# A change to a kernel

A Trainium2 kernel in Tile for eight cores. Each change is traced through the code before it is run; then its result is given, and at the end why.

## The inputs

From the reference program:

~~~python
D_MODEL = 1024
BATCH = 1
SEQ = 256
DEPTH = 2
N_RET_HEADS = 4
RET_QK_DIM = D_MODEL // N_RET_HEADS
RET_V_DIM = 2 * RET_QK_DIM
RET_QK_TOTAL = N_RET_HEADS * RET_QK_DIM
RET_V_TOTAL = N_RET_HEADS * RET_V_DIM
RET_IN_WIDTH = 2 * RET_QK_TOTAL + 2 * RET_V_TOTAL
RET_CHUNK = 128
ROPE_BASE = 10000.0
POOL_WINDOWS = (2, 4, 8, 16)
POOL_GROUPS = len(POOL_WINDOWS)
POOL_GROUP_WIDTH = D_MODEL // POOL_GROUPS
D_FF = ((8 * D_MODEL // 3 + 255) // 256) * 256
N_EXPERTS = 8
TOP_K = 2
D_FF_EXPERT = 7 * D_MODEL // 2
MOE_BLOCK = 256
N_MOD = 6
EPS = 1e-6
N_A = (DEPTH + 1) // 2
N_B = DEPTH // 2
kernel_name = 'hybrid_retention_pool_moe_adaln'
_drawn_inputs = setup_float32
def setup_float32(seed: int = 0) -> dict:
    key = jax.random.key(0)
    ks = jax.random.split(key, 24)
    f32 = jnp.float32
    nrm = lambda k, shape, s: jax.random.normal(k, shape, f32) * s
    D = D_MODEL
    return {
        'x': nrm(ks[0], (BATCH, SEQ, D), 1.0),
        'c': nrm(ks[1], (BATCH, D), 1.0),
        'ada_w': nrm(ks[2], (DEPTH, D, N_MOD * D), 0.5 * D ** -0.5),
        'ada_b': nrm(ks[3], (DEPTH, N_MOD * D), 0.01),
        'norm_gain': 1.0 + nrm(ks[4], (DEPTH, 2, D), 0.05),
        'ret_w_in': nrm(ks[5], (N_A, D, RET_IN_WIDTH), D ** -0.5),
        'ret_gn_gain': 1.0 + nrm(ks[6], (N_A, RET_V_TOTAL), 0.05),
        'ret_w_out': nrm(ks[7], (N_A, RET_V_TOTAL, D), RET_V_TOTAL ** -0.5),
        'ffn_w_gate': nrm(ks[8], (N_A, D, D_FF), D ** -0.5),
        'ffn_w_up': nrm(ks[9], (N_A, D, D_FF), D ** -0.5),
        'ffn_w_down': nrm(ks[10], (N_A, D_FF, D), D_FF ** -0.5),
        'pool_w': nrm(ks[11], (N_B, POOL_GROUPS, POOL_GROUP_WIDTH, POOL_GROUP_WIDTH), POOL_GROUP_WIDTH ** -0.5),
        'pool_b': nrm(ks[12], (N_B, POOL_GROUPS, POOL_GROUP_WIDTH), 0.01),
        'pool_scale': 1.0 + nrm(ks[13], (N_B, D), 0.1),
        'moe_router': nrm(ks[14], (N_B, D, N_EXPERTS), D ** -0.5),
        'moe_w_gate': nrm(ks[15], (N_B, N_EXPERTS, D, D_FF_EXPERT), D ** -0.5),
        'moe_w_up': nrm(ks[16], (N_B, N_EXPERTS, D, D_FF_EXPERT), D ** -0.5),
        'moe_w_down': nrm(ks[17], (N_B, N_EXPERTS, D_FF_EXPERT, D), D_FF_EXPERT ** -0.5),
        'final_norm_gain': 1.0 + nrm(ks[18], (D,), 0.05),
    }
def setup_float32(seed=0):
    import zlib
    import numpy as np
    out = dict(_drawn_inputs(seed))
    spreads = {}
    factors = {'ada_b': 3.062, 'ret_gn_gain': 5.315, 'pool_b': 23.048, 'pool_scale': 2.676}
    for name, (base, spread) in spreads.items():
        noise = np.random.default_rng([zlib.crc32(name.encode()), seed]).standard_normal(out[name].shape)
        drawn = base * np.exp(spread * noise) if base else spread * noise
        out[name] = __import__('jax').numpy.asarray(drawn.astype(out[name].dtype))
    for name, factor in factors.items():
        out[name] = (out[name] * factor).astype(out[name].dtype)
    return out
def setup_inputs():
    return {k: jnp.asarray(v).astype(jnp.bfloat16) for k, v in setup_float32(0).items()}
~~~

## The kernel

This version passes the check below. Parts that the changes do not touch are left out, as marked.

~~~python
import numpy as np
import ml_dtypes
import concourse.bass as bass
from concourse import mybir
A8 = ("core_a", "core_b", "hbm")
BF = mybir.dt.bfloat16
F32 = mybir.dt.float32
ALU = mybir.AluOpType
ACT = mybir.ActivationFunctionType
AX = mybir.AxisListType
G8 = [list(range(8))]
EPS = 1e-6
# ... lines 13 to 27 left out
def _consts():
    bf = ml_dtypes.bfloat16
    half = 128
    inv = 10000.0 ** (-np.arange(half, dtype=np.float64) / half)
    ang = inv[:, None] * np.arange(256)[None, :]
    cs = np.concatenate([np.cos(ang), np.cos(ang), np.sin(ang), np.sin(ang)], axis=1)
    ident = np.eye(128)
    lstrict = np.triu(np.ones((128, 128)), 1)
# ... lines 36 to 59 stand in the diff
    for h in range(4):
        lg = np.log1p(-(2.0 ** (-5.0 - h)))
        w = (2, 4, 8, 16)[h]
        for j in range(256):
            d = np.where(t >= j, np.exp(lg * np.maximum(t - j, 0)), 0.0) / 16.0
            dec[h, j % 128, j // 128] = d
            b = np.where((t >= j) & (t - j < w), 1.0 / np.minimum(t + 1.0, w), 0.0)
            b[j] -= 1.0
            band[h, j % 128, j // 128] = b
    oh = np.zeros((8, 128, 8))
    for k in range(8):
        oh[k, :, k] = 1.0
    f = lambda a: np.ascontiguousarray(a.astype(bf))
    return dict(a=f(shared_a), b=f(shared_b), c=f(shared_c), dec=f(dec), band=f(band),
                oh=np.ascontiguousarray(oh.astype(np.float32)))
def kernel(tc, ins, outs):
# ... lines 76 to 78 left out
def _kernel(tc, ins, outs):
    nc = tc.nc
    C = _consts()
    T = {k: nc.inline_tensor(v, name="cst_" + k) for k, v in C.items()}
    SYNC = mybir.DependencyInfo(mybir.DependencyClass.Sync, mybir.DependencyReason.DATA)
    with (tc.sbuf_pool(name="main", bufs=1) as P, tc.sbuf_pool(name="wts", bufs=18) as W,
# ... lines 85 to 87 left out
        def bank(dtype=F32):
            return PS.tile([128, 512 if dtype == F32 else 1024], dtype, tag="b", name="bk")
        def mm(out, l, r, start, stop):
            nc.tensor.matmul(out, lhsT=l, rhs=r, start=start, stop=stop)
        def tl(shape, dt, name, tag=None, bufs=None):
            if tag is None:
                return P.tile(shape, dt, name=name)
            return P.tile(shape, dt, tag=tag, bufs=bufs, name=name)
        def t1(shape, dt, name):
            return tl(shape, dt, name, "t1", 10)
        def t2(shape, dt, name):
            return tl(shape, dt, name, "t2", 4)
        def th(shape, dt, name):
            return tl(shape, dt, name, "thb", 6)
        V, A, G = nc.vector, nc.scalar, nc.gpsimd
        c8 = tl([8, 128], BF, "c8")
        A.dma_start(out=c8[:], in_=ins["c"].rearrange("o (a f) -> (o a) f", a=8))
        ident = tl([128, 128], BF, "ident")
        A.dma_start(out=ident[:], in_=T["a"][:, :])
        rows = tl([128, 128], BF, "rows")
        G.dma_start(out=rows[0:96], in_=ins["ada_b"].rearrange("l (m f) -> (l m) f", f=128))
        G.dma_start(out=rows[96:128], in_=ins["norm_gain"].rearrange("l j (s f) -> (l j s) f", f=128))
# ... lines 110 to 116 stand in the diff
                tc.add_manual_dep(i.ins, stream[-DEPTH].ins.name, SYNC, reason="stream depth")
            stream.append(i)
            return i
        def part_(t, o, n, **kw):
            v = t[:, o:o + n]
            return v.rearrange("p (a f) -> p a f", **kw) if kw else v
        def kload(dst, src, pieces):
            n = dst.shape[1]
            st = n // pieces
            for i in range(pieces):
                sload(dst[:, i * st:(i + 1) * st], src[:, i * st:(i + 1) * st])
        adv = [ins["ada_w"][l].rearrange("(kc p) f -> p kc f", p=128) for l in range(2)]
        B0 = blk()
        aA = part_(B0, 0, 2048, a=8)
        kload(aA, adv[0][:, :, bass.ds(pid * 256, 256)], 2)
        BX = blk()
        xf = part_(BX, 0, 2048, a=2)
        xsrc = ins["x"][0].rearrange("(c p) f -> p c f", p=128)
# ... lines 135 to 155 left out
        kload(wo, ins["ret_w_out"][0].rearrange("(c p) f -> p c f", p=128), 2)
        sload(xin[:], xsrc[:, :, bass.ds(pid * 128, 128)])
        B4, B5, B6 = blk(), blk(), blk()
        fg = part_(B4, 0, 2816, a=8)
        kload(fg, ins["ffn_w_gate"][0].rearrange("(kc p) f -> p kc f", p=128), 2)
        fu = part_(B5, 0, 2816, a=8)
        kload(fu, ins["ffn_w_up"][0].rearrange("(kc p) f -> p kc f", p=128), 2)
        BC, BD = blk(), blk()
        aC = part_(BC, 0, 4096, a=8)
        kload(aC, adv[1][:, :, bass.ds(pid * 768, 512)], 4)
        aD = part_(BD, 0, 2048, a=8)
        kload(aD, adv[1][:, :, bass.ds(pid * 768 + 512, 256)], 2)
        fd = part_(B6, 0, 3072, a=3)
        kload(fd[:, 0:2], ins["ffn_w_down"][0, 0:256].rearrange("(c p) f -> p c f", p=128), 2)
        sload(fd[0:96, 2], ins["ffn_w_down"][0, 256:352])
        pw = tl([128, 2, 128], BF, "pw")
        sload(pw[:], ins["pool_w"][0, 0].rearrange("(c p) f -> p c f", p=128))
        band = tl([128, 2, 256], BF, "band")
# ... lines 174 to 187 stand in the diff
        NG = 7
        moe_w = []
        def load_moe(g):
            tg, tu, td = (part_(blk(), 0, 4096, a=a) for a in (8, 8, 4))
            kload(tg, WG[:, :, g * 512:g * 512 + 512], 4)
            kload(tu, WU[:, :, g * 512:g * 512 + 512], 4)
            kload(td, WD[:, g * 4:g * 4 + 4, :], 4)
            moe_w.append((tg, tu, td))
# ... lines 196 to 198 left out
        G.dma_start(out=rows2[0:2], in_=ins["ret_gn_gain"].rearrange("o (b f) -> (o b) f", b=2))
        G.dma_start(out=rows2[2:3], in_=ins["pool_b"].rearrange("o g f -> (o g) f"))
        G.dma_start(out=rows2[3:4], in_=ins["pool_scale"][:, :])
        zz = tl([128, 512], BF, "zz")
        V.memset(zz[:], 0.0)
# ... lines 204 to 208 left out
        pidv = V.partition_id()
        slot0 = V.snap((pidv // 2) * 2)
# ... lines 211 to 213 left out
        def warm(n):
            for _ in range(n):
                mm(wm[:], zz[:, 0:128], zz[:], True, True)
        def table(f):
            A.activation(dmy[:], epst[:], f)
        def exchange(items, sems=1):
            outs_ = [it[0] for it in items]
            with tc.collective(replica_groups=G8, shared_outs=outs_, sems=sems) as cc:
                tot = [0] * sems
                dst = [[] for _ in range(sems)]
                for it in items:
                    d, s_, kind, pat = it[:4]
                    k = it[4] if len(it) > 4 else 0
                    tot[k] += cc.remote_dma_broadcast_einops(d, s_, remote_sem=cc.sems[k], **{kind: pat})
                    dst[k].append(d)
                for k in range(sems):
                    cc.wait_inc(cc.sems[k], tot[k], acquire=dst[k])
# ... lines 231 to 238 left out
        V.tensor_copy(out=ccol[:], in_=tp[:, 0:8])
        tp2 = bank(BF)
        nc.tensor.transpose(tp2[:, 0:128], rows[:], ident[:])
        cols = tl([128, 132], F32, "cols")
        V.tensor_copy(out=cols[:, 0:128], in_=tp2[:, 0:128])
        warm(2)
        mods = tl([128, 12, 8], F32, "mods")
        modf = mods[:].rearrange("p m s -> p (m s)")
        own = tl([128, 12], F32, "own")
        def mod_mm(ws, name):
            pm = bank()
            i = 0
            for w in ws:
                for b in range(w.shape[2] // 128):
                    for kc in range(8):
                        mm(pm[:, i:i + 1], w[:, kc, b * 128:b * 128 + 128], ccol[:, kc:kc + 1], kc == 0, kc == 7)
                    i += 1
            t = tl([128, i], F32, name)
            V.tensor_copy(out=t[:], in_=pm[:, 0:i])
            r = tl([128, 8, i], F32, name + "r")
            return t, r
        def mod_finish(r, c0, n):
            V.tensor_add(out=modf[:, c0:c0 + 8 * n], in0=r[:].rearrange("p r j -> p (r j)"), in1=cols[:, c0:c0 + 8 * n])
            m0, m1 = c0 // 8, c0 // 8 + n
            V.tensor_copy(out=own[:, m0:m1], in_=mods[:, m0:m1, bass.ds(pidv, 1)].rearrange("p m o -> p (m o)"))
        def acol(l, m, gi, name):
            a = tl([128, 8], F32, name)
            V.scalar_tensor_tensor(out=a[:], in0=mods[:, l * 6 + m], scalar=1.0,
                                   in1=cols[:, 96 + gi * 8:104 + gi * 8], op0=ALU.add, op1=ALU.mult)
            return a
        def pick(a, name):
            o = tl([128, 1], F32, name)
            V.tensor_copy(out=o[:], in_=a[:, bass.ds(pidv, 1)])
# ... lines 272 to 278 stand in the diff
        V.scalar_tensor_tensor(out=sqx[:, 1], in0=xf[:, 1], scalar=1.0, in1=xf[:, 1], op0=ALU.mult, op1=ALU.mult,
                               accum_out=ssq[:, 1:2])
        sdx = tl([128, 2], F32, "sdx")
# ... lines 282 to 305 stand in the diff
        m2 = t2([128, 2, 2, 256], BF, "m2")
        rq = t2([128, 2, 2, 256], BF, "rq")
        for z, (bb, w) in enumerate(((bq, wq), (bk_, wk))):
            for b in range(2):
                for kc in range(8):
                    mm(bb[:, b * 256:b * 256 + 256], w[:, kc, b * 128:b * 128 + 128], hn[:, kc, :], kc == 0, kc == 7)
            A.copy(out=qk[:, z].rearrange("p a f -> p (a f)"), in_=bb[:])
            V.tensor_mul(out=m1[:, z], in0=qk[:, z], in1=cs[:, 0:2])
# ... lines 314 to 316 left out
        vs = t1([128, 2, 256], BF, "vs")
        sg = t1([128, 2, 256], BF, "sg")
        pt = tl([128, 384], BF, "pt")
        for c, bb in enumerate((bv0, bv1)):
            for kc in range(8):
                mm(bb[:], hn[:, kc, c * 128:c * 128 + 128], wvg[:, kc, :], kc == 0, kc == 7)
            V.tensor_copy(out=vs[:, c], in_=bb[:, 0:256])
            A.activation(sg[:, c], bb[:, 256:512], ACT.Silu)
            if c == 0:
                bs = bank()
                for d in range(2):
                    mm(bs[:, 0:256], rq[:, 1, d, 0:128], rq[:, 0, d, :], d == 0, d == 1)
                for d in range(2):
# ... lines 330 to 345 stand in the diff
                  (mBr[:], mB[:], "repeat", "R p f -> S p R f", 1)], sems=2)
        tpx = bank(BF)
        nc.tensor.transpose(tpx[:, 0:4], rows2[:], ident[0:4, 0:4])
        V.tensor_copy(out=cols[:, 128:132], in_=tpx[:, 0:4])
        tp3 = bank(BF)
        for c in range(2):
# ... lines 352 to 366 stand in the diff
        gsd = tl([128, 2], F32, "gsd")
        A.activation(gsd[:], gva[:], ACT.Sqrt, bias=epst[:])
# ... lines 369 to 387 stand in the diff
            for bp in range(4):
                bb = bank()
                for b2 in range(2):
                    b = bp * 2 + b2
                    for i, (l, r) in enumerate(chunks):
                        mm(bb[:, b2 * 256:b2 * 256 + 256], l[:, b * 128:b * 128 + 128], r, i == 0, i == len(chunks) - 1)
                dst = part[:, bp * 2:bp * 2 + 2].rearrange("p a f -> p (a f)")
                if bp % 2 == 0:
                    V.tensor_copy(out=dst, in_=bb[:])
                else:
                    A.copy(out=dst, in_=bb[:])
            exchange([(rec[:], part[:], "rearrange", "R p S f -> S p R f")] + extra, sems=sems)
            if mid:
                mid()
            bb = bank()
# ... lines 403 to 436 stand in the diff
            for c in range(2):
# ... lines 438 to 447 stand in the diff
            V.tensor_reduce(out=sm[:], in_=sr[:].rearrange("p r f -> p f r"), axis=AX.X, op=ALU.add)
            sd = tl([128, 2], F32, "sd" + tag)
            A.activation(sd[:], sm[:], ACT.Sqrt, bias=epst[:], scale=1.0 / 1024)
            rs = tl([128, 2], F32, "rs" + tag)
            V.reciprocal(out=rs[:], in_=sd[:])
            return rs
        def row_bc(cols_, n, out, eng):
            bb = bank()
            for i in range(n):
                dg = th([128, 128], BF, "dg")
# ... lines 458 to 482 stand in the diff
        table(ACT.Sqrt)
        warm(1)
        st3 = {}
        def mid_f():
            mod_finish(mCr, 48, 6)
            a3 = acol(1, 1, 2, "a3")
            a4 = acol(1, 4, 3, "a4")
            a3o, a4o = pick(a3, "a3o"), pick(a4, "a4o")
            xa = t1([128, 256], F32, "x1a")
            V.tensor_scalar(out=xa[:], in0=x1[:], scalar1=a3o[:], scalar2=None, op0=ALU.mult)
            ga = tl([128, 1], F32, "ga3")
            V.tensor_mul(out=ga[:], in0=own[:, 5:6], in1=a3o[:])
            gs = tl([128, 1], F32, "gs")
            V.tensor_mul(out=gs[:], in0=own[:, 8:9], in1=cols[:, 131:132])
            gb = tl([128, 1], F32, "gb")
            V.tensor_mul(out=gb[:], in0=gs[:], in1=cols[:, 130:131])
            rwf = tl([128, 8], F32, "rwf")
            V.tensor_scalar(out=rwf[:], in0=rw[:], scalar1=a4o[:], scalar2=None, op0=ALU.mult)
            rws = tl([128, 8], F32, "rws")
            V.tensor_copy(out=rws[:], in_=rw[:])
            identf = tl([128, 128], F32, "identf")
            V.tensor_copy(out=identf[:], in_=ident[:])
            shb = th([128, 128], F32, "shb") if False else tl([128, 128], F32, "shb")
            V.tensor_copy(out=shb[:], in_=own[:, 9:10].broadcast_to([128, 128]))
            a4r = tl([128, 128], F32, "a4r")
            row_bc(a4o, 1, a4r[:], A.copy)
            gsr_ = tl([128, 128], F32, "gsr_")
            row_bc(gs, 1, gsr_[:], A.copy)
# ... lines 511 to 520 stand in the diff
        for c in range(2):
# ... lines 522 to 528 stand in the diff
                mm(bz[:, c * 128:c * 128 + 128], ur[:, bass.ds(slotp + kc, 1), c * 128:c * 128 + 128].rearrange("p o f -> p (o f)"),
                   pw[:, kc, :], kc == 0, kc == 1)
        rs3 = rstd_cols(sr, "n3")
        zt = th([128, 256], BF, "zt")
        V.tensor_scalar(out=zt[:, 0:128], in0=bz[:, 0:128], scalar1=rs3[:, 0:1], scalar2=None, op0=ALU.mult)
        A.activation(zt[:, 128:256], bz[:, 128:256], ACT.Copy, scale=rs3[:, 1:2])
        bf_ = bank()
        mm(bf_[:, 0:128], zt[:, 0:128], band[:, 0, 0:128], True, True)
        mm(bf_[:, 128:256], zt[:, 0:128], band[:, 0, 128:256], True, False)
        mm(bf_[:, 128:256], zt[:, 128:256], band[:, 1, 128:256], False, True)
        bt_ = bank()
        mm(bt_[:, 0:128], band[:, 0, 0:128], zt[:, 0:128], True, True)
        mm(bt_[:, 128:256], band[:, 0, 128:256], zt[:, 0:128], True, False)
        mm(bt_[:, 128:256], band[:, 1, 128:256], zt[:, 128:256], False, True)
        x3 = tl([128, 256], F32, "x3", "x", 3)
        V.tensor_add(out=x3[:], in0=bf_[:, 0:256], in1=x2b[:])
        x3t = t1([128, 2, 128], F32, "x3t")
        V.tensor_add(out=x3t[:].rearrange("p c f -> p (c f)"), in0=bt_[:, 0:256], in1=x2t[:])
        stt = tl([128, 26], F32, "stt")
        sq4 = th([128, 2, 128], BF, "sq4")
        for c in range(2):
            A.activation(sq4[:, c], x3t[:, c], ACT.Square, accum_out=stt[:, 16 + c:17 + c])
        bl = bank()
        for c in range(2):
            mm(bl[:, c * 8:c * 8 + 8], x3[:, c * 128:c * 128 + 128], st3["rwf"][:], True, True)
        mm(bl[:, 16:24], st3["shb"][:], st3["rws"][:], True, True)
        utx = t1([128, 4, 128], BF, "utx")
        for c in range(2):
            V.tensor_mul(out=utx[:, c], in0=x3t[:, c], in1=st3["a4r"][:])
        V.tensor_copy(out=stt[:, 0:16], in_=bl[:, 0:16])
        V.tensor_copy(out=stt[:, 18:26], in_=bl[:, 16:24])
        V.tensor_copy(out=utx[:, 2:4], in_=x3t[:])
        str_ = tl([128, 8, 26], F32, "str_")
        h4 = tl([128, 8, 2, 128], BF, "h4", "hn", 1)
        xr = tl([128, 2, 128], BF, "xr")
        exchange([(str_[:], stt[:], "repeat", "R p f -> S p R f", 0),
                  (h4[:], utx[:, 0:2], "repeat", "R p c f -> S p R c f", 1)]
# ... lines 566 to 572 stand in the diff
        A.activation(sd4[:], sm[:, 16:18], ACT.Sqrt, bias=epst[:], scale=1.0 / 1024)
        table(ACT.Silu)
        rs4 = tl([128, 2], F32, "rs4")
# ... lines 576 to 601 stand in the diff
            V.tensor_scalar(out=Gr[:, c], in0=iota, scalar1=posm[:, c:c + 1], scalar2=rs4[:, c:c + 1],
                            op0=ALU.is_equal, op1=ALU.mult)
        bh = [bank(), bank()]
        he = tl([128, 8, 128], BF, "he")
        for r in range(8):
            src = bh[r // 4][:, (r % 4) * 128:(r % 4) * 128 + 128]
            for c in range(2):
                mm(src, h4[:, r, c, :], Gr[:, c], c == 0, c == 1)
        for r in range(8):
            src = bh[r // 4][:, (r % 4) * 128:(r % 4) * 128 + 128]
            if r % 2 == 0:
                V.tensor_scalar(out=he[:, r], in0=src, scalar1=mods[:, 9, r:r + 1], scalar2=None, op0=ALU.add)
            else:
                A.activation(he[:, r], src, ACT.Identity, bias=mods[:, 9, r:r + 1])
        df = tl([128, 2], F32, "df")
        V.tensor_sub(out=df[:], in0=mx[:, :, 0], in1=mx[:, :, 1])
# ... lines 618 to 624 stand in the diff
        V.tensor_scalar(out=gt[:], in0=gt[:], scalar1=0.5, scalar2=None, op0=ALU.add)
        Gg = th([128, 2, 128], BF, "Gg")
        for c in range(2):
            V.tensor_scalar(out=Gg[:, c], in0=iota, scalar1=posm[:, c:c + 1], scalar2=gt[:, c:c + 1],
                            op0=ALU.is_equal, op1=ALU.mult)
# ... lines 630 to 637 stand in the diff
            for b in range(4):
                st_, sp_ = (g == 0 and b == 0), (g == NG - 1 and b == 3)
                mm(by0[:], ac[:, b * 128:b * 128 + 128], td[:, b, 0:512], st_, sp_)
                mm(by1[:], ac[:, b * 128:b * 128 + 128], td[:, b, 512:1024], st_, sp_)
        for g in range(NG):
            tg, tu, td = moe_w[g]
            bgt, but = bank(), bank()
            for bb, w in ((bgt, tg), (but, tu)):
                for b in range(4):
                    for kc in range(8):
                        mm(bb[:, b * 128:b * 128 + 128], w[:, kc, b * 128:b * 128 + 128], he[:, kc], kc == 0, kc == 7)
            sl = t2([128, 512], F32, "sl")
            A.activation(sl[:], bgt[:], ACT.Silu)
            ac = tl([128, 512], BF, "ac", "ac", 3)
            V.tensor_mul(out=ac[:], in0=sl[:], in1=but[:])
            acs.append(ac)
            if g > 0:
                down(g - 1)
            if g == 0:
                load_moe(6)
            if g == 1:
                btg = bank(BF)
                for c in range(2):
# ... lines 661 to 726 stand in the diff
~~~

## The check

Each version is built for the chip and then run in the instruction-level simulator with its race detector on. The run must end, and the outputs must be finite and agree with the reference within bounds. A version can fail by a data race, a semaphore race, a deadlock, NaN or inf, wrong values, a read of memory that it has not written, or a refusal by the build. The simulator fills memory that was never written with NaN and refuses most reads of bytes that still belong to an earlier tile. Tile gives a tile its slot at its first write; tiles of one tag take their slots in the order in which the code first writes them, while other ready work may be reordered; a deadlock over slots is found when the kernel is built.

## Change 1, to the kernel above

~~~diff
--- before.py
+++ after.py
@@ -36,24 +36,21 @@
     iota = np.tile(np.arange(128)[None, :], (128, 1))
     zsel = np.zeros((128, 240))
     for p in range(128):
-        zsel[p, 112 + p % 16] = 1.0
+        zsel[p, 112 + 4 * (p % 16)] = 1.0
     x3sel = np.zeros((128, 2, 64))
     for r in range(8):
         for a in range(16):
-            x3sel[r * 16 + a, r % 2, (r // 2) * 16 + a] = 1.0
+            x3sel[r * 16 + a, r % 2, a * 4 + r // 2] = 1.0
     x3w = np.zeros((128, 2, 192))
     x3w[:, :, 64:128] = x3sel
     qsum = np.zeros((128, 128))
     for p in range(128):
         for q in range(128):
-            if p // 64 == q // 64 and p % 16 == q % 16:
+            if p // 4 == q // 4:
                 qsum[p, q] = 1.0
     shared_a = np.concatenate([ident], axis=1)
     shared_b = cs
-    mq = np.zeros((128, 4, 128))
-    for p in range(128):
-        mq[:, (p % 64) // 16, p] = 1.0
-    shared_c = np.concatenate([lstrict, iota, zsel, x3w.reshape(128, 384), qsum, mq.reshape(128, 512)], axis=1)
+    shared_c = np.concatenate([lstrict, iota, zsel, x3w.reshape(128, 384), qsum], axis=1)
     t = np.arange(256)
     dec = np.zeros((4, 128, 2, 256))
     band = np.zeros((4, 128, 2, 256))
@@ -110,7 +107,7 @@
         pid = nc.sync.partition_id()
         hid = nc.sync.snap(pid // 2)
         stream = []
-        DEPTH = 4
+        DEPTH = 3
         def sload(out, in_):
             i = nc.sync.dma_start(out=out, in_=in_)
             if len(stream) >= DEPTH:
@@ -174,14 +171,12 @@
         sload(band[:], T["band"][bass.ds(hid, 1)].rearrange("o p c f -> (o p) c f"))
         rw = tl([128, 8], BF, "rw")
         sload(rw[:], ins["moe_router"][0])
-        cc_ = tl([128, 1520], BF, "cc_")
+        cc_ = tl([128, 1008], BF, "cc_")
         sload(cc_[:], T["c"][:, :])
         lstrict, iota = cc_[:, 0:128], cc_[:, 128:256]
         zsel, qsum = cc_[:, 256:496], cc_[:, 880:1008]
         x3w = cc_[:, 496:880].rearrange("p (h f) -> p h f", h=2)
-        mqs = cc_[:, 1008:1520].rearrange("p (q f) -> p q f", q=4)
-        oh = tl([128, 8], F32, "oh")
-        sload(oh[:], T["oh"][bass.ds(pid, 1)].rearrange("o p f -> (o p) f"))
+        qsf = tl([128, 128], F32, "qsf")
         WG = ins["moe_w_gate"][0, 0].rearrange("(kc p) f -> p kc f", p=128)
         WU = ins["moe_w_up"][0, 0].rearrange("(kc p) f -> p kc f", p=128)
         WD = ins["moe_w_down"][0, 0].rearrange("(b p) f -> p b f", p=128)
@@ -272,7 +267,7 @@
             return o
         mA, mAr = mod_mm([aA], "mA")
         exchange([(mAr[:], mA[:], "repeat", "R p f -> S p R f")])
-        warm(5)
+        warm(7)
         ssq = tl([128, 2], F32, "ssq")
         sqx = tl([128, 2, 1024], BF, "sqx", "hn", 1)
         A.activation(sqx[:, 0], xf[:, 0], ACT.Square, accum_out=ssq[:, 0:1])
@@ -282,24 +277,22 @@
         A.activation(sdx[:], ssq[:], ACT.Sqrt, bias=epst[:], scale=1.0 / 1024)
         rsx = tl([128, 2], F32, "rsx")
         V.reciprocal(out=rsx[:], in_=sdx[:])
-        A.activation(xf[:, 1], xf[:, 1], ACT.Copy, scale=rsx[:, 1:2])
-        V.tensor_scalar(out=xf[:, 0], in0=xf[:, 0], scalar1=rsx[:, 0:1], scalar2=None, op0=ALU.mult)
-        table(ACT.Silu)
-        tps = []
-        for kp in range(4):
-            bx_ = bank(BF)
-            tps.append(bx_)
-            for c in range(2):
-                for k2 in range(2):
-                    kc = kp * 2 + k2
-                    nc.tensor.transpose(bx_[:, k2 * 256 + c * 128:k2 * 256 + c * 128 + 128], xf[:, c, kc * 128:kc * 128 + 128], ident[:])
+        for c in range(2):
+            V.tensor_scalar(out=xf[:, c], in0=xf[:, c], scalar1=rsx[:, c:c + 1], scalar2=None, op0=ALU.mult)
+        tps = [bank(BF) for _ in range(4)]
+        for c in range(2):
+            for kc in range(8):
+                nc.tensor.transpose(tps[kc % 4][:, (kc // 4) * 256 + c * 128:(kc // 4) * 256 + c * 128 + 128], xf[:, c, kc * 128:kc * 128 + 128], ident[:])
         mod_finish(mAr, 0, 2)
         a1 = acol(0, 1, 0, "a1")
         hn = tl([128, 8, 256], BF, "hn1", "hn", 1)
-        for kp in range(4):
-            kc = kp * 2
-            V.tensor_scalar(out=hn[:, kc], in0=tps[kp][:, 0:256], scalar1=a1[:, kc:kc + 1], scalar2=modf[:, kc:kc + 1], op0=ALU.mult, op1=ALU.add)
-            A.activation(hn[:, kc + 1], tps[kp][:, 256:512], ACT.Identity, scale=a1[:, kc + 1:kc + 2], bias=modf[:, kc + 1:kc + 2])
+        for kc in range(8):
+            src = tps[kc % 4][:, (kc // 4) * 256:(kc // 4) * 256 + 256]
+            if kc % 2 == 0:
+                V.tensor_scalar(out=hn[:, kc], in0=src, scalar1=a1[:, kc:kc + 1], scalar2=modf[:, kc:kc + 1], op0=ALU.mult, op1=ALU.add)
+            else:
+                A.activation(hn[:, kc], src, ACT.Identity, scale=a1[:, kc:kc + 1], bias=modf[:, kc:kc + 1])
+        table(ACT.Silu)
         bq, bk_, bv0, bv1 = bank(), bank(), bank(), bank()
         qk = t2([128, 2, 2, 256], BF, "qk")
         m1 = t2([128, 2, 2, 256], BF, "m1")
@@ -330,16 +323,17 @@
                     mm(bs[:, 256:384], rq[:, 1, d, 128:256], rq[:, 0, d, 128:256], d == 0, d == 1)
                 V.tensor_mul(out=pt[:, 0:256], in0=bs[:, 0:256], in1=dec[:, 0])
                 V.tensor_mul(out=pt[:, 256:384], in0=bs[:, 256:384], in1=dec[:, 1, 128:256])
-        table(ACT.Sqrt)
-        bo = bank()
-        mm(bo[:, 0:256], pt[:, 0:128], vs[:, 0, :], True, True)
-        mm(bo[:, 256:512], pt[:, 128:256], vs[:, 0, :], True, False)
-        mm(bo[:, 256:512], pt[:, 256:384], vs[:, 1, :], False, True)
+        bo = [bank(), bank()]
+        mm(bo[0][:, 0:256], pt[:, 0:128], vs[:, 0, :], True, True)
+        mm(bo[1][:, 0:256], pt[:, 128:256], vs[:, 0, :], True, False)
+        mm(bo[1][:, 0:256], pt[:, 256:384], vs[:, 1, :], False, True)
         gst = tl([128, 4], F32, "gst")
         osq = t1([128, 2, 256], BF, "osq")
-        V.tensor_reduce(out=gst[:, 0:2], in_=bo[:].rearrange("p (c f) -> p c f", c=2), axis=AX.X, op=ALU.add)
-        for c in range(2):
-            A.activation(osq[:, c], bo[:, c * 256:c * 256 + 256], ACT.Square, accum_out=gst[:, 2 + c:3 + c])
+        for c in range(2):
+            V.tensor_reduce(out=gst[:, c:c + 1], in_=bo[c][:, 0:256], axis=AX.X, op=ALU.add)
+        for c in range(2):
+            A.activation(osq[:, c], bo[c][:, 0:256], ACT.Square, accum_out=gst[:, 2 + c:3 + c])
+        table(ACT.Sqrt)
         gsr = tl([128, 8, 4], F32, "gsr")
         mB, mBr = mod_mm([aB], "mB")
         exchange([(gsr[:], gst[:], "repeat", "R p f -> S p R f"),
@@ -352,15 +346,12 @@
             nc.tensor.transpose(tp3[:, c * 128:c * 128 + 128], xin[:, c, :], ident[:])
         x0 = tl([128, 256], F32, "x0", "x", 3)
         V.tensor_copy(out=x0[:], in_=tp3[:, 0:256])
-        warm(7)
-        gsp = tl([128, 2, 4], F32, "gsp")
+        warm(9)
         gsu = tl([128, 4], F32, "gsu")
-        V.tensor_copy(out=gsp[:], in_=gsr[:, bass.ds(slot0, 2), :])
-        V.tensor_add(out=gsu[:], in0=gsp[:, 0], in1=gsp[:, 1])
-        gmu = tl([128, 2], F32, "gmu")
-        V.tensor_scalar(out=gmu[:], in0=gsu[:, 0:2], scalar1=-1.0 / 512, scalar2=None, op0=ALU.mult)
+        V.tensor_add(out=gsu[:], in0=gsr[:, bass.ds(slot0, 1), :].rearrange("p o f -> p (o f)"),
+                     in1=gsr[:, bass.ds(slot0 + 1, 1), :].rearrange("p o f -> p (o f)"))
         gm2 = tl([128, 2], F32, "gm2")
-        V.tensor_mul(out=gm2[:], in0=gmu[:], in1=gmu[:])
+        V.scalar_tensor_tensor(out=gm2[:], in0=gsu[:, 0:2], scalar=1.0 / 512 / 512, in1=gsu[:, 0:2], op0=ALU.mult, op1=ALU.mult)
         gva = tl([128, 2], F32, "gva")
         V.scalar_tensor_tensor(out=gva[:], in0=gsu[:, 2:4], scalar=1.0 / 512, in1=gm2[:], op0=ALU.mult, op1=ALU.subtract)
         V.tensor_scalar(out=gva[:], in0=gva[:], scalar1=0.0, scalar2=None, op0=ALU.max)
@@ -369,19 +360,28 @@
         grs = tl([128, 2], F32, "grs")
         V.reciprocal(out=grs[:], in_=gsd[:])
         gnb = tl([128, 2], F32, "gnb")
-        V.tensor_mul(out=gnb[:], in0=gmu[:], in1=grs[:])
+        V.scalar_tensor_tensor(out=gnb[:], in0=gsu[:, 0:2], scalar=-1.0 / 512, in1=grs[:], op0=ALU.mult, op1=ALU.mult)
         on = t1([128, 2, 256], BF, "on")
         yt = t1([128, 2, 256], BF, "yt")
         y = t1([128, 2, 256], BF, "y")
-        A.activation(on[:, 1], bo[:, 256:512], ACT.Identity, scale=grs[:, 1:2], bias=gnb[:, 1:2])
-        V.tensor_scalar(out=on[:, 0], in0=bo[:, 0:256], scalar1=grs[:, 0:1], scalar2=gnb[:, 0:1], op0=ALU.mult, op1=ALU.add)
-        by_ = bank(BF)
+        A.activation(on[:, 1], bo[1][:, 0:256], ACT.Identity, scale=grs[:, 1:2], bias=gnb[:, 1:2])
+        V.tensor_scalar(out=on[:, 0], in0=bo[0][:, 0:256], scalar1=grs[:, 0:1], scalar2=gnb[:, 0:1], op0=ALU.mult, op1=ALU.add)
+        by_ = [bank(BF), bank(BF)]
         for c in range(2):
             V.tensor_mul(out=yt[:, c], in0=on[:, c], in1=sg[:, c])
             for b in range(2):
-                nc.tensor.transpose(by_[:, b * 256 + c * 128:b * 256 + c * 128 + 128], yt[:, c, b * 128:b * 128 + 128], ident[:])
-        V.tensor_scalar(out=y[:, 0], in0=by_[:, 0:256], scalar1=cols[:, 128:129], scalar2=None, op0=ALU.mult)
-        A.activation(y[:, 1], by_[:, 256:512], ACT.Copy, scale=cols[:, 129:130])
+                nc.tensor.transpose(by_[b][:, c * 128:c * 128 + 128], yt[:, c, b * 128:b * 128 + 128], ident[:])
+        V.tensor_scalar(out=y[:, 0], in0=by_[0][:, 0:256], scalar1=cols[:, 128:129], scalar2=None, op0=ALU.mult)
+        A.activation(y[:, 1], by_[1][:, 0:256], ACT.Copy, scale=cols[:, 129:130])
+        mod_finish(mBr, 16, 4)
+        a2 = acol(0, 4, 1, "a2")
+        a2o = pick(a2, "a2o")
+        x0a = t1([128, 256], F32, "x0a")
+        V.tensor_scalar(out=x0a[:], in0=x0[:], scalar1=a2o[:], scalar2=None, op0=ALU.mult)
+        ga2 = tl([128, 1], F32, "ga2")
+        V.tensor_mul(out=ga2[:], in0=own[:, 2:3], in1=a2o[:])
+        ub1 = tl([128, 258], BF, "ub1")
+        V.tensor_copy(out=ub1[:, 256:258], in_=own[:, 3:4].broadcast_to([128, 2]))
         def proj_rs(chunks, tag, extra=[], sems=1, mid=None):
             part = tl([128, 8, 256], BF, "pa" + tag, "part", 1)
             rec = tl([128, 8, 256], BF, "re" + tag, "rec", 1)
@@ -403,34 +403,17 @@
             for r in range(8):
                 mm(bb[:, 0:256], ident[:], rec[:, r, :], r == 0, r == 7)
             return bb
-        fb = tl([128, 3, 2], F32, "fb")
-        st2 = {}
+        FB = ((0, 128), (128, 128), (256, 96))
+        mm1 = {}
         def mid_o():
-            mod_finish(mBr, 16, 4)
-            a2 = acol(0, 4, 1, "a2")
-            a2o = pick(a2, "a2o")
-            xa = t1([128, 256], F32, "x0a")
-            V.tensor_scalar(out=xa[:], in0=x0[:], scalar1=a2o[:], scalar2=None, op0=ALU.mult)
-            ga = tl([128, 1], F32, "ga2")
-            V.tensor_mul(out=ga[:], in0=own[:, 2:3], in1=a2o[:])
-            sh2 = tl([128, 8], BF, "sh2")
-            V.tensor_copy(out=sh2[:], in_=mods[:, 3])
-            st2.update(a2o=a2o, xa=xa, ga=ga)
-            pb = bank()
-            for b, (f0, fn) in enumerate(FB):
-                for z, w in enumerate((fg, fu)):
-                    for kc in range(8):
-                        mm(pb[0:fn, b * 2 + z:b * 2 + z + 1], w[:, kc, f0:f0 + fn], sh2[:, kc:kc + 1], kc == 0, kc == 7)
-            for b, (f0, fn) in enumerate(FB):
-                V.tensor_copy(out=fb[0:fn, b], in_=pb[0:fn, b * 2:b * 2 + 2])
-            warm(6)
-        FB = ((0, 128), (128, 128), (256, 96))
+            mm1["t"] = mod_mm([aC, aD], "mC")
+            warm(2)
         bb = proj_rs([(wo[:, 0], y[:, 0]), (wo[:, 1], y[:, 1])], "o", mid=mid_o)
-        def residual_send(bb, g, ga, xo, xa, tag):
-            ub = tl([128, 256], BF, "ub" + tag, "un", 2)
-            V.scalar_tensor_tensor(out=ub[:], in0=bb[:, 0:256], scalar=ga, in1=xa[:], op0=ALU.mult, op1=ALU.add)
+        mC, mCr = mm1["t"]
+        def residual_send(bb, g, ga, xo, xa, ub, w, tag, extra=[]):
             xn = tl([128, 256], F32, "x" + tag, "x", 3)
             V.scalar_tensor_tensor(out=xn[:], in0=bb[:, 0:256], scalar=g, in1=xo[:], op0=ALU.mult, op1=ALU.add)
+            V.scalar_tensor_tensor(out=ub[:, 0:256], in0=bb[:, 0:256], scalar=ga, in1=xa[:], op0=ALU.mult, op1=ALU.add)
             sq = th([128, 256], BF, "sq" + tag)
             A.activation(sq[:], xn[:], ACT.Square)
             ps = bank()
@@ -438,10 +421,10 @@
                 mm(ps[:, c:c + 1], sq[:, c * 128:c * 128 + 128], ones[:, 0:1], True, True)
             ss = tl([128, 2], F32, "ss" + tag)
             V.tensor_copy(out=ss[:], in_=ps[:, 0:2])
-            ur = tl([128, 8, 256], BF, "ur" + tag, "ur", 1)
+            ur = tl([128, 8, w], BF, "ur" + tag, "ur", 1)
             sr = tl([128, 8, 2], F32, "sr" + tag)
             exchange([(ur[:], ub[:], "repeat", "R p f -> S p R f"),
-                      (sr[:], ss[:], "repeat", "R p f -> S p R f", 1)], sems=2)
+                      (sr[:], ss[:], "repeat", "R p f -> S p R f", 1)] + extra, sems=2 + len(extra))
             return xn, ur, sr
         def rstd_cols(sr, tag):
             sm = tl([128, 2], F32, "sm" + tag)
@@ -458,25 +441,28 @@
                 V.tensor_scalar(out=dg[:], in0=ident[:], scalar1=cols_[:, i:i + 1], scalar2=None, op0=ALU.mult)
                 mm(bb[:, i * 128:i * 128 + 128], ones[:], dg[:], True, True)
             eng(out=out, in_=bb[:, 0:n * 128])
-        x1, ur, sr = residual_send(bb, own[:, 2:3], st2["ga"][:], x0, st2["xa"], "1")
-        mC, mCr = mod_mm([aC, aD], "mC")
+        x1, ur, sr = residual_send(bb, own[:, 2:3], ga2[:], x0, x0a, ub1, 258, "1",
+                                   [(mCr[:], mC[:], "repeat", "R p f -> S p R f", 2)])
         warm(5)
         rs2 = rstd_cols(sr, "n2")
         rsb = t1([128, 256], F32, "rsb")
         act = tl([128, 3, 256], BF, "fact")
+        fb = tl([128, 3, 2], F32, "fb")
         for b, (f0, fn) in enumerate(FB):
             bgt, but = bank(), bank()
             for kc in range(8):
-                mm(bgt[0:fn, 0:256], fg[:, kc, f0:f0 + fn], ur[:, kc, :], kc == 0, kc == 7)
+                mm(bgt[0:fn, 0:257], fg[:, kc, f0:f0 + fn], ur[:, kc, 0:257], kc == 0, kc == 7)
             if b == 0:
                 row_bc(rs2, 2, rsb[:], A.copy)
                 table(ACT.Silu)
+            V.tensor_copy(out=fb[0:fn, b, 0:1], in_=bgt[0:fn, 256:257])
             tg_ = t1([128, 256], F32, "tg_")
             V.tensor_mul(out=tg_[0:fn], in0=bgt[0:fn, 0:256], in1=rsb[0:fn])
             sl_ = t1([128, 256], F32, "sl_")
             A.activation(sl_[0:fn], tg_[0:fn], ACT.Silu, bias=fb[0:fn, b, 0:1])
             for kc in range(8):
-                mm(but[0:fn, 0:256], fu[:, kc, f0:f0 + fn], ur[:, kc, :], kc == 0, kc == 7)
+                mm(but[0:fn, 0:257], fu[:, kc, f0:f0 + fn], ur[:, kc, 0:257], kc == 0, kc == 7)
+            V.tensor_copy(out=fb[0:fn, b, 1:2], in_=but[0:fn, 256:257])
             tu_ = t1([128, 256], F32, "tu_")
             V.tensor_mul(out=tu_[0:fn], in0=but[0:fn, 0:256], in1=rsb[0:fn])
             V.scalar_tensor_tensor(out=act[0:fn, b], in0=tu_[0:fn], scalar=fb[0:fn, b, 1:2], in1=sl_[0:fn], op0=ALU.add, op1=ALU.mult)
@@ -511,10 +497,10 @@
             for c in range(2):
                 V.tensor_mul(out=pw[:, c], in0=pw[:, c], in1=gsr_[:])
             st3.update(a4o=a4o, xa=xa, ga=ga, gb=gb, rwf=rwf, rws=rws, identf=identf, shb=shb, a4r=a4r)
-            warm(5)
-        bb = proj_rs([(fd[:, 0], act[:, 0]), (fd[:, 1], act[:, 1]), (fd[0:96, 2], act[0:96, 2])], "f",
-                     [(mCr[:], mC[:], "repeat", "R p f -> S p R f", 1)], sems=2, mid=mid_f)
-        x2, ur, sr = residual_send(bb, own[:, 5:6], st3["ga"][:], x1, st3["xa"], "2")
+            warm(3)
+        bb = proj_rs([(fd[:, 0], act[:, 0]), (fd[:, 1], act[:, 1]), (fd[0:96, 2], act[0:96, 2])], "f", mid=mid_f)
+        ub2 = tl([128, 256], BF, "ub2")
+        x2, ur, sr = residual_send(bb, own[:, 5:6], st3["ga"][:], x1, st3["xa"], ub2, 256, "2")
         x2b = t1([128, 256], F32, "x2b")
         V.tensor_scalar(out=x2b[:], in0=x2[:], scalar1=st3["gb"][:], scalar2=None, op0=ALU.add)
         bxt = bank()
@@ -522,7 +508,7 @@
             mm(bxt[:, c * 128:c * 128 + 128], x2b[:, c * 128:c * 128 + 128], st3["identf"][:], True, True)
         x2t = t1([128, 256], F32, "x2t")
         A.copy(out=x2t[:], in_=bxt[:, 0:256])
-        warm(7)
+        warm(2)
         bz = bank()
         for c in range(2):
             for kc in range(2):
@@ -566,7 +552,10 @@
                  + [(xr[:, c], utx[:, 2 + c], "rearrange", "R (S a) f -> S (R a) f", 2) for c in range(2)], sems=3)
         for g in range(2, 6):
             load_moe(g)
-        warm(7)
+        g2bc = tl([128, 1024], F32, "g2bc", "ur", 1)
+        for hh in range(2):
+            row_bc(mods[:, 11, hh * 4:hh * 4 + 4], 4, g2bc[:, hh * 512:hh * 512 + 512], A.copy)
+        warm(3)
         sm = tl([128, 26], F32, "sm4")
         V.tensor_reduce(out=sm[:], in_=str_[:].rearrange("p r f -> p f r"), axis=AX.X, op=ALU.add)
         sd4 = tl([128, 2], F32, "sd4")
@@ -576,26 +565,21 @@
         V.reciprocal(out=rs4[:], in_=sd4[:])
         lg = tl([128, 2, 8], F32, "lg")
         mx = tl([128, 2, 8], F32, "mx")
-        le = tl([128, 2], F32, "le")
-        lt = tl([128, 2, 8], F32, "lt")
         for c in range(2):
             V.scalar_tensor_tensor(out=lg[:, c], in0=sm[:, c * 8:c * 8 + 8], scalar=rs4[:, c:c + 1], in1=sm[:, 18:26],
                                    op0=ALU.mult, op1=ALU.add)
         for c in range(2):
             V.max(out=mx[:, c], in_=lg[:, c])
-            V.tensor_mul(out=lt[:, c], in0=lg[:, c], in1=oh[:])
-        V.tensor_reduce(out=le[:], in_=lt[:], axis=AX.X, op=ALU.add)
-        mask = tl([128, 2], F32, "mask")
-        V.tensor_tensor(out=mask[:], in0=le[:], in1=mx[:, :, 1], op=ALU.is_ge)
+        le = lg[:, :, bass.ds(pidv, 1)].rearrange("p c o -> p (c o)")
         maskb = tl([128, 2], BF, "maskb")
-        V.tensor_copy(out=maskb[:], in_=mask[:])
+        V.tensor_tensor(out=maskb[:], in0=le, in1=mx[:, :, 1], op=ALU.is_ge)
         bp_ = bank()
         mm(bp_[:, 0:1], lstrict, maskb[:, 0:1], True, True)
         mm(bp_[:, 1:2], lstrict, maskb[:, 1:2], True, False)
         mm(bp_[:, 1:2], ones[:], maskb[:, 0:1], False, True)
         posm = tl([128, 2], F32, "posm")
         big = tl([128, 2], F32, "big")
-        V.tensor_scalar(out=big[:], in0=mask[:], scalar1=-1000.0, scalar2=1000.0, op0=ALU.mult, op1=ALU.add)
+        V.tensor_scalar(out=big[:], in0=maskb[:], scalar1=-1000.0, scalar2=1000.0, op0=ALU.mult, op1=ALU.add)
         V.tensor_add(out=posm[:], in0=bp_[:, 0:2], in1=big[:])
         Gr = th([128, 2, 128], BF, "Gr")
         for c in range(2):
@@ -618,7 +602,7 @@
         tnh = tl([128, 2], F32, "tnh")
         A.activation(tnh[:], df[:], ACT.Tanh, scale=0.5)
         ist = tl([128, 2], F32, "ist")
-        V.tensor_tensor(out=ist[:], in0=le[:], in1=mx[:, :, 0], op=ALU.is_ge)
+        V.tensor_tensor(out=ist[:], in0=le, in1=mx[:, :, 0], op=ALU.is_ge)
         V.tensor_scalar(out=ist[:], in0=ist[:], scalar1=1.0, scalar2=-0.5, op0=ALU.mult, op1=ALU.add)
         gt = tl([128, 2], F32, "gt")
         V.tensor_mul(out=gt[:], in0=ist[:], in1=tnh[:])
@@ -630,8 +614,6 @@
         by0, by1 = bank(), bank()
         acs = []
         GT = tl([128, 2, 128], BF, "GT")
-        g2t = t1([128, 256], F32, "g2t")
-        x3l = t1([128, 256], F32, "x3l")
         fgb = t1([128, 256], BF, "fgb")
         def down(g):
             ac, td = acs[g], moe_w[g][2]
@@ -661,66 +643,51 @@
                     nc.tensor.transpose(btg[:, c * 128:c * 128 + 128], Gg[:, c], ident[:])
                 V.tensor_copy(out=GT[:].rearrange("p c f -> p (c f)"), in_=btg[:, 0:256])
             if g == 2:
-                bx = bank()
-                for c in range(2):
-                    for hf in range(2):
-                        o = 64 - c * 64
-                        mm(bx[:, hf * 128 + c * 256:hf * 128 + c * 256 + 128], x3w[:, hf, o:o + 128], xr[:, c, :], True, True)
-                A.copy(out=x3l[:], in_=bx[:, 0:256])
-                V.tensor_add(out=x3l[:], in0=x3l[:], in1=bx[:, 256:512])
-                bg2 = bank()
-                for hf in range(2):
-                    for q in range(4):
-                        dg = th([128, 128], BF, "dg2")
-                        V.tensor_scalar(out=dg[:], in0=ident[:], scalar1=mods[:, 11, q * 2 + hf:q * 2 + hf + 1], scalar2=None, op0=ALU.mult)
-                        mm(bg2[:, hf * 128:hf * 128 + 128], mqs[:, q], dg[:], q == 0, q == 3)
-                A.copy(out=g2t[:], in_=bg2[:, 0:256])
-                fgn = ins["final_norm_gain"].rearrange("(q f) -> q f", q=4)
-                for q in range(4):
-                    for c in range(2):
-                        G.dma_start(out=fgb[c * 64 + q * 16:c * 64 + q * 16 + 16], in_=fgn[q:q + 1, :].broadcast_to([16, 256]))
-        down(NG - 1)
+                V.tensor_copy(out=qsf[:], in_=qsum)
+                G.dma_start(out=fgb[:], in_=ins["final_norm_gain"].rearrange("(o q f) -> o q f", o=1, q=4).broadcast_to([32, 4, 256]))
+        ac, td = acs[NG - 1], moe_w[NG - 1][2]
+        ys = t2([128, 1024], BF, "ys")
+        for hh, byh in enumerate((by0, by1)):
+            for b in range(4):
+                mm(byh[:], ac[:, b * 128:b * 128 + 128], td[:, b, hh * 512:hh * 512 + 512], False, b == 3)
+            V.tensor_mul(out=ys[:, hh * 512:hh * 512 + 512], in0=byh[:], in1=g2bc[:, hh * 512:hh * 512 + 512])
         table(ACT.Sqrt)
-        ys = t2([128, 1024], BF, "ys")
-        V.tensor_copy(out=ys[:, 0:512], in_=by0[:])
-        A.copy(out=ys[:, 512:1024], in_=by1[:])
+        bx = bank()
+        mm(bx[:, 0:256], zz[:, 0:128], zz[:, 0:256], True, False)
+        for c in range(2):
+            for hf in range(2):
+                o = 64 - c * 64
+                mm(bx[:, hf * 128:hf * 128 + 128], x3w[:, hf, o:o + 128], xr[:, c, :], False, False)
         part = tl([128, 2, 1024], BF, "partm", "part", 1)
         rec = tl([128, 2, 1024], BF, "recm", "rec", 1)
-        for c in range(2):
-            for hh in range(2):
+        for hh in range(2):
+            for c in range(2):
                 bb = bank()
                 mm(bb[:], GT[:, c], ys[:, hh * 512:hh * 512 + 512], True, True)
-                if hh == 0:
-                    V.tensor_copy(out=part[:, c, 0:512], in_=bb[:])
+                if c == 0:
+                    A.copy(out=part[:, c, hh * 512:hh * 512 + 512], in_=bb[:])
                 else:
-                    A.copy(out=part[:, c, 512:1024], in_=bb[:])
+                    V.tensor_copy(out=part[:, c, hh * 512:hh * 512 + 512], in_=bb[:])
         exchange([(rec[:, c], part[:, c], "rearrange", "R (S a) f -> S (R a) f", c) for c in range(2)], sems=2)
-        warm(6)
-        bx = bank()
+        warm(4)
         for c in range(2):
             for q in range(4):
-                o = 112 - (c * 64 + q * 16)
-                mm(bx[:, 0:256], zsel[:, o:o + 128], rec[:, c, q * 256:q * 256 + 256], c == 0 and q == 0, c == 1 and q == 3)
-        fx = t1([128, 256], F32, "fx")
-        V.tensor_mul(out=fx[:], in0=bx[:, 0:256], in1=g2t[:])
-        V.tensor_add(out=fx[:], in0=fx[:], in1=x3l[:])
+                o = 112 - (c * 64 + q)
+                mm(bx[:, 0:256], zsel[:, o:o + 128], rec[:, c, q * 256:q * 256 + 256], False, c == 1 and q == 3)
         fsq = t1([128, 256], F32, "fsq")
         fss = tl([128, 1], F32, "fss")
-        A.activation(fsq[:], fx[:], ACT.Square, accum_out=fss[:])
-        fsb = tl([128, 1], BF, "fsb")
-        V.tensor_copy(out=fsb[:], in_=fss[:])
+        A.activation(fsq[:], bx[:, 0:256], ACT.Square, accum_out=fss[:])
         bf2 = bank()
-        mm(bf2[:, 0:1], qsum, fsb[:], True, True)
+        mm(bf2[:, 0:1], qsf[:], fss[:], True, True)
         fsd = tl([128, 1], F32, "fsd")
         A.activation(fsd[:], bf2[:, 0:1], ACT.Sqrt, bias=epst[:], scale=1.0 / 1024)
         frs = tl([128, 1], F32, "frs")
         V.reciprocal(out=frs[:], in_=fsd[:])
         fo = th([128, 256], BF, "fo")
-        V.scalar_tensor_tensor(out=fo[:], in0=fx[:], scalar=frs[:], in1=fgb[:], op0=ALU.mult, op1=ALU.mult)
+        V.scalar_tensor_tensor(out=fo[:], in0=bx[:, 0:256], scalar=frs[:], in1=fgb[:], op0=ALU.mult, op1=ALU.mult)
         fr = tl([128, 8, 256], BF, "fr", "ur", 1)
         exchange([(fr[:], fo[:], "repeat", "R p f -> S p R f")])
-        ov = outs[0][0].rearrange("(c r a) (q f) -> c q a r f", c=2, r=8, q=4)
-        for c in range(2):
-            for q in range(4):
-                eng = nc.sync if q % 2 == 0 else nc.scalar
-                eng.dma_start(out=ov[c, q], in_=fr[c * 64 + q * 16:c * 64 + q * 16 + 16])
+        ov = outs[0][0].rearrange("(c r a) (q f) -> c (a q) r f", c=2, r=8, q=4)
+        for c in range(2):
+            eng = nc.sync if c == 0 else nc.scalar
+            eng.dma_start(out=ov[c], in_=fr[c * 64:c * 64 + 64])
~~~

### Trace

1. Hunks, in order.
 - Constants: `zsel`, `x3sel` and `qsum` move to an interleaved row order (4a+q); `mq` is dropped, so `shared_c` shrinks.
 - `DEPTH` 4→3.
 - `cc_` is 1008 wide; the tile `oh` is gone; `qsf` F32 is new.
 - xf scaling and transposes use four banks, kc%4.
 - `bo` and `by_` become two banks each; gsr statistics are read through dynamic slices.
 - The a2 / x0a / ga2 work moves ahead of `proj_rs`; new `ub1` is 258 wide.
 - `mid_o` now computes mC; mCr travels on semaphore 2 of the first residual exchange.
 - The FFN matmuls take 257 columns; `fb` comes from column 256.
 - `ub2` is new; `g2bc` is new in tag "ur".
 - `le` is a dynamic slice of `lg`; `maskb` is written directly.
 - The tail: the last `down` is inlined, `ys` is scaled, `bx` accumulates across the exchange, and fgb and the output use new layouts.

2. Constant widths. 128+128+240+384+128 = 1008, matching `cc_`; the qsum slice 880:1008 ends exactly there. No printed line still uses `mqs` or the tile `oh`. `st2` and `gmu` are also gone from every printed reader.

3. Does the new row order agree everywhere? `rec` has row R·16+a on core S. `zsel[p, 112 + 4*(p%16)]` with `o = 112-(c*64+q)` puts a at output row c·64+q+4a. For c=0, q=0, a=0 this is row 0; for c=1, q=3, a=15 it is 127, with o=45 and window 45..172 inside 240. For the residual, sender r = 2q+hf goes to `a*4 + r//2` in half hf; window o=64 or 0 gives row c·64+4a+q, columns hf·128. Sender r holds features r·128 on, which is q·256+hf·128. The two agree. `qsum` sums groups p//4, the four quarters of one token. The output view `c (a q) r f` has a stride 1024 and q stride 256, and 4·256 = 1024, so (a q) merges to one stride and row 4a+q is right.

4. fgb: the source is broadcast to [32,4,256], the destination is [128,256]. Row 4a+q gets quarter q, and 32·4·256 = 128·256 elements in the same order. The destination is walked through dim 0 and the row, so no partition step sits in a later dim. The two ranks differ in form; the Trainium skill does not say whether a builder asks for equal rank, and no printed line settles it. A residual doubt remains.

5. The transposes: kc=0 and kc=4 share bank 0 at columns 0 and 256, kc=3 and kc=7 bank 3. Even kc are read by Vector from banks 0 and 2, odd kc by Scalar from banks 1 and 3, so no bank has two reading engines. Each transpose is 128 wide, even and aligned, which the PSUM page of the Trainium skill requires for 2-byte transposes. `hn1` takes sqx's slot only after the squares have written it, and those precede `rsx`.

6. `bo[0]` and `bo[1]`: bo[1] opens with start at pt 128:256 and adds pt 256:384, each in its own bank. gm2 = sum²/512², gva = sumsq/512 − gm2, gnb = −sum/512·grs; equal to the old values. Both `slot0` slices are on Vector, where `slot0` was snapped. `by_[b]` gives one bank per reading engine.

7. Is `own[:, 3:4]` written before ub1 reads it? `mod_finish(mBr, 16, 4)` fills m 2..5 just above, after the exchange waited on mBr's semaphore. Columns 256:258 of ub1 are written there, 0:256 in `residual_send`, so the exchange of `ub[:]` reads no unwritten byte. Receivers have `ur` [128,8,258]. In the FFN, column 256 of `ur[:, kc]` is shard kc of the shift, so the product is the old fb. 257 F32 columns are 1028 bytes, inside a bank. `fb[0:fn, b, 0:1]` is copied before the Silu reads it, index 1 before the last op.

8. mC: `mid_o` runs inside `proj_rs` before `mC, mCr = mm1["t"]`; aC and aD were loaded ahead of fd, so no later load gates them. mCr is item semaphore 2 with `sems=2 + len(extra)` = 3, and k=0,1,2 each get a total and a wait. `mod_finish(mCr, 48, 6)` in mid_f comes after. With the second call extra is empty and sems is 2.

9. Tag "ur", one slot: ur1, ur2, g2bc, fr. Could g2bc wait forever? Its first write is a Scalar copy needing ur2's last reader, the bz matmuls, which come before x3 and the h4 exchange. Sizes are 4128, 4096, 4096 and 4096 bytes. fr follows the ys multiplies that read g2bc; remote writes into fr go through `shared_outs` in the same collective form as ur. mods row 11 is set by mCr, so `row_bc` reads written values. Its eight dg tiles in "thb" (6 slots) are released by matmuls already in PE order.

10. Space: `un` (2×512) and 1024 of cc_ leave; qsf 512, ub1 516, ub2 512 and 32 of ur arrive. No growth overall.

11. Routing: `lg[:, :, bass.ds(pidv, 1)]` picks the same logit exactly, so the ≥ comparisons with mx keep ties. maskb holds 0 or 1, exact in bf16; big is 0 or 1000.

12. MoE tail: at g=6 `down(5)` runs; the inlined group uses start False and stop at b=3, as sp_ did. by0 and by1 opened with start at g=0, b=0. Each ys multiply reads one PSUM and one SBUF input. Scaling by the feature gate before GT commutes with the token scatter.

13. bx: does the start flag clear partial sums? `mm(bx[:, 0:256], zz..., True, False)` sets bits on all 256 columns and four quadrants; every later write is False and adds. The PSUM page says VectorE/ScalarE writes leave bits alone, and warm goes to `wm`. No other start falls in bx while it is live. bx coexists with at most four `bb`, by0 and by1 being freed by ys; the pool's bank count is in unprinted lines. Readers are Scalar Square, then Vector after frs, which depends on that Square, so they cannot collide.

14. qsf × fss is F32 with F32, legal as identf × x2b already is; qsf is copied at g=2, before use. `fgb` is read last, after its DMA.

15. Weighing: no line shows a fault. The riskiest new access is the long-lived bx, closed by the zero matmul with start over columns 0:256; the fgb shape is the remaining doubt. The forecast is that it passes.

Verdict before the run: it passes the check (chance of passing: 77 in 100).

### Result

The version passed the check.

## Why change 1 passed

A near version was refused by the build:

~~~text
ValueError: Not enough space for pool "wts" with 144 kb per partition, max_allocated=0 in MemoryType.SB. There was 140.1875 kb per partition left
Pool allocated at kernel.py:94
~~~

From that version to this one (the hunks that bear on the fault; 4 others are left out):

~~~diff
--- before.py
+++ after.py
@@ -47,12 +47,9 @@
     for p in range(128):
         for q in range(128):
-            if p // 64 == q // 64 and p % 16 == q % 16:
+            if p // 4 == q // 4:
                 qsum[p, q] = 1.0
     shared_a = np.concatenate([ident], axis=1)
     shared_b = cs
-    mq = np.zeros((128, 4, 128))
-    for p in range(128):
-        mq[:, (p % 64) // 16, p] = 1.0
-    shared_c = np.concatenate([lstrict, iota, zsel, x3w.reshape(128, 384), qsum, mq.reshape(128, 512)], axis=1)
+    shared_c = np.concatenate([lstrict, iota, zsel, x3w.reshape(128, 384), qsum], axis=1)
     t = np.arange(256)
     dec = np.zeros((4, 128, 2, 256))
@@ -175,10 +172,9 @@
         rw = tl([128, 8], BF, "rw")
         sload(rw[:], ins["moe_router"][0])
-        cc_ = tl([128, 1520], BF, "cc_")
+        cc_ = tl([128, 1008], BF, "cc_")
         sload(cc_[:], T["c"][:, :])
         lstrict, iota = cc_[:, 0:128], cc_[:, 128:256]
         zsel, qsum = cc_[:, 256:496], cc_[:, 880:1008]
         x3w = cc_[:, 496:880].rearrange("p (h f) -> p h f", h=2)
-        mqs = cc_[:, 1008:1520].rearrange("p (q f) -> p q f", q=4)
         qsf = tl([128, 128], F32, "qsf")
         WG = ins["moe_w_gate"][0, 0].rearrange("(kc p) f -> p kc f", p=128)
@@ -557,5 +553,5 @@
         for g in range(2, 6):
             load_moe(g)
-        g2bc = tl([128, 1024], F32, "g2bc")
+        g2bc = tl([128, 1024], F32, "g2bc", "ur", 1)
         for hh in range(2):
             row_bc(mods[:, 11, hh * 4:hh * 4 + 4], 4, g2bc[:, hh * 512:hh * 512 + 512], A.copy)
~~~

The near version broke on SBUF space. `W` asks for 18 slots; the 144 kb in the message makes 8 KiB a slot. The near version was refused with 140.1875 kb left, a shortfall of 3.8125 KiB, or 3904 bytes per partition.

Two differing places return space. `g2bc = tl([128, 1024], F32, "g2bc", "ur", 1)` puts 4096 bytes into the existing one-slot "ur" tag, already 4128 bytes wide for the 258-column `ur`; untagged, `g2bc` had its own slot. Dropping `mq` and narrowing `cc_` from 1520 to 1008 BF columns returns 1024 bytes. Together that is 5120 bytes, leaving about 1216 by this count. `g2bc` alone would cover the shortfall by 192 bytes, and `cc_` alone would not; neither alone was run.

The message shows that SBUF pools open together must fit together; that tiles of one tag share slots sized to the largest is how Tile allocates them.

Sharing is safe because the slot's uses follow one another: the `bz` matmuls read the second `ur` before `x3` and the exchange that precede `row_bc`, and the `ys` multiplies read `g2bc` before `fo`, and so `fr`, is formed.

On a chip. No chip run of this version is shown, and a pass in the simulator leaves that open.

The trace in hindsight. Steps 9 and 10 decided it: step 9 puts `g2bc` in the single "ur" slot (4128, 4096, 4096, 4096 bytes, recounted), and step 10 finds no growth. Its listed items recount as 2048 bytes leaving against 512+516+512+32 = 1572 arriving. Step 10 did not set out that an untagged `g2bc` would cost 4096 bytes, the difference that matters most in the near version.

The pass settles, for the build and simulator, step 4's doubt over the [32,4,256] source and [128,256] destination, and step 13's over the bank count, which rested on left-out lines.

To carry over. When a change adds a large tile near the SBUF limit, add up the bytes with and without its tag, and check that every earlier tile in that slot has had its last read before the new first write.
